# A change to a kernel

A Trainium2 kernel in raw Bass. Each change is traced through the code before it is run; then its result is given, and at the end why.

## The inputs

From the reference program:

~~~python
D_MODEL = 1024
BATCH = 1
SEQ = 256
DEPTH = 2
HEAD_DIM = 64
MLA_HEADS = 8
MLA_Q_RANK = 256
MLA_KV_RANK = 128
MLA_NOPE = 64
MLA_ROPE = 32
MLA_V = 64
DSA_HEADS = 4
IDX_HEADS = 8
IDX_DIM = 32
DSA_TOPK_MAX = 256
DIL_CONFIGS = ((128, 1), (512, 4), (2048, 16))
DIL_HEADS = 4
MIX_WIDTH = (MLA_HEADS + DSA_HEADS + DIL_HEADS) * HEAD_DIM
ROPE_THETA = 500000.0
ROT_HEAD_DIMS = HEAD_DIM // 4
ROT_IDX_DIMS = IDX_DIM // 4
Q_BLOCK = 128
N_GROUPS = 4
EXPERTS_PER_GROUP = 8
TOP_K_IN_GROUP = 2
EXPERT_HIDDEN = 256
DEEPNORM_ALPHA = (2.0 * DEPTH) ** 0.25
DEEPNORM_BETA = (8.0 * DEPTH) ** -0.25
LN_EPS = 1e-5
RMS_EPS = 1e-6
NEG_INF = -1e30
IN_SPLITS = (MLA_Q_RANK, MLA_KV_RANK, MLA_ROPE,
             DSA_HEADS * HEAD_DIM, HEAD_DIM, HEAD_DIM,
             IDX_HEADS * IDX_DIM, IDX_DIM, IDX_HEADS,
             3 * len(DIL_CONFIGS) * DIL_HEADS * HEAD_DIM)
IN_COLS = sum(IN_SPLITS)
GRID_W = 64
CTX_LEN = 256
N_MIXERS = 3
D_FF = 4 * D_MODEL
GLA_HEADS = 4
def setup_inputs(seed=0):
    out = dict(first_inputs(seed))
    for name, value in second_inputs(seed + 1).items():
        if name != "x":
            out[name + "_2"] = value
    return out
def setup_inputs(seed=0):
    import zlib
    import numpy as np
    out = dict(_drawn_inputs(seed))
    spreads = {}
    factors = {'mla_q_norm': 8.0,
     'mla_kv_norm': 8.0,
     'router_group_b': 8.0,
     'router_expert_b': 7.84,
     'gla_b_a2_2': 5.053,
     'gla_norm_2': 23.309,
     'ssd_conv_b_2': 8.0,
     'ssd_d_2': 8.0,
     'ssd_norm_2': 27.277}
    for name, (base, spread) in spreads.items():
        noise = np.random.default_rng([zlib.crc32(name.encode()), seed]).standard_normal(out[name].shape)
        drawn = base * np.exp(spread * noise) if base else spread * noise
        out[name] = __import__('jax').numpy.asarray(drawn.astype(out[name].dtype))
    for name, factor in factors.items():
        out[name] = (out[name] * factor).astype(out[name].dtype)
    return out
~~~

## The kernel

This version passes the check below. Parts that the changes do not touch are left out, as marked.

~~~python
import math
from contextlib import ExitStack
import numpy as np
import concourse.bass as bass
from concourse import mybir
F32 = mybir.dt.float32
F32R = mybir.dt.float32r
I32 = mybir.dt.int32
ALU = mybir.AluOpType
ACT = mybir.ActivationFunctionType
AX = mybir.AxisListType.X
P = 128
D = 1024
KT = D // P
SEQ = 256
# ... lines 16 to 27 left out
CHUNK = 512
# ... lines 29 to 32 left out
QUADS, MQ, PAIR = 12, 8, 256
PAIRS = QUADS // 2
STEPS_E = [(0, None), (1, 8), (2, None), (3, 9), (4, None), (5, 10), (6, 11), (7, None)]
TURN_OF = {q: n for n, q in enumerate(q for step in STEPS_E for q in step if q is not None)}
GATHER_IN = {0: 4, 1: 1, 3: 2, 4: 5, 5: 3}
GATHERS = [0] + list(GATHER_IN.values())
MC_IOTA, MC_LT, MC_ONE, MC_E32, MC_OVR, MC_THR, MC_J, MC_PAIR, MC_PQ = 0, 256, 384, 512, 544, 576, 584, 600, 606
# ... lines 40 to 81 left out
class Ring:
# ... lines 83 to 89 left out
    def bank(self, key):
        return self.at[key][0]
    def claim(self, eng, key, l=0, step=0):
        b, i = self.at[key]
        eng.wait_ge(self.empty[b], l * self.uses[b] + (i + 1) + step)
    def filled(self, eng, key, l=0, step=0):
        b, i = self.at[key]
        eng.wait_ge(self.full[b], l * self.uses[b] + (i + 2) + step)
    def read(self, eng, key, l=0, step=0):
# ... lines 99 to 102 left out
    def read_done(self, ins, key):
        ins.then_inc(self.empty[self.at[key][0]], 1)
def plan_block1(full, empty):
# ... lines 106 to 129 left out
    for n, k in enumerate(keys):
# ... lines 131 to 137 left out
    for a, o in STEPS_E:
        r.plan(("gu", a), 4)
        if o is not None:
# ... lines 141 to 145 left out
        if o is not None:
            r.plan(("hT", o), 7)
        for n in range(2):
            r.plan(("d", a, n), (6 if o is None else 4) + n)
        if o is not None:
# ... lines 151 to 156 left out
def block1(nc, io, c, XA, W, WLO, next_landed, dram_ada):
    X = XA[:, 0:TT, :]
    with ExitStack() as ctx:
        place = [ctx]
        def sb(name, shape, dt=F32):
            return place[0].enter_context(nc.sbuf_tensor(name, shape, dt))
        def sem(name):
            return ctx.enter_context(nc.semaphore(name))
        ident, tab = c["ident"], c["tab"]
        bank = c["banks"]
# ... lines 167 to 175 left out
        M8 = sb("M8", [P, 8])
        DW = sb("DW", [P, 3, TT, 3, 4])
        RT = sb("RT", [P, 6, TT, NROUT])
        BN = sb("BN", [P, TT, 2, 6])
        MV = sb("MV", [P, TT, 2])
# ... lines 181 to 186 stand in the diff
        with ExitStack() as low:
            XTH = low.enter_context(nc.sbuf_tensor("XTH", [P, KT, SEQ], F32R))
            XTL = low.enter_context(nc.sbuf_tensor("XTL", [P, KT, SEQ], F32R))
        QT = sb("QT", [P, 2, 4, SEQ])
# ... lines 191 to 193 left out
        with ExitStack() as low:
            WDH0 = low.enter_context(nc.sbuf_tensor("WDH0", [P, KT, CHUNK], F32R))
# ... lines 196 to 205 left out
        with ExitStack() as low:
            WDH = [WDH0, low.enter_context(nc.sbuf_tensor("WDH1", [P, KT, CHUNK], F32R))]
        CQT = sb("CQT", [P, 3, SEQ])
        O = sb("O", [P, TT, D])
# ... lines 210 to 216 left out
        WC = sb("WC", [P, 4, 2, D])
# ... lines 218 to 226 left out
        SELG = sb("SELG", [P, TT, PAIR], F32R)
        DG = sb("DG", [P, 2, 2, TT, P])
        ranked = DG[:].rearrange("p a s t n -> p (a s t n)")[:, 0:5 * NEXP].rearrange("p (b e) -> p b e", e=NEXP)
        MS, MS2 = ranked[:, 0:2], ranked[:, 2:5]
# ... lines 231 to 238 stand in the diff
        empty = [sem(f"a_empty{b}") for b in range(8)]
        r = plan_block1(full, empty)
        w_in = [sem(f"a_dense_landed{s}") for s in range(2)]
# ... lines 242 to 264 left out
        hot_rdy = sem("a_hot_experts")
        slot_rdy, wsel_rdy = sem("a_slots"), sem("a_pair_weights")
        diag_rdy = sem("a_diagonals")
        ids_rdy = sem("a_overflow_ids")
# ... lines 269 to 274 stand in the diff
        arow = sem("a_ada_rows")
        ctx_in = sem("a_context_rows")
        vec_in, cond_rdy = sem("a_condition_vectors"), sem("a_condition_ready")
        arow_st, acol_in = sem("a_ada_rows_stored"), sem("a_ada_columns")
# ... lines 279 to 288 left out
        block = ctx.enter_context(nc.Block())
# ... lines 290 to 295 left out
        def chunk_src(l, n, half):
            if n < N_IN:
                c0, c1 = n * CHUNK, min(IN_COLS, (n + 1) * CHUNK)
# ... lines 299 to 307 left out
            n0 = (n - MIX0) * CHUNK
            src = io["w_o"].rearrange("l (k p) n -> l p k n", p=P)[bass.ds(l, 1), :, 4 * half:4 * half + 4, n0:n0 + CHUNK]
            return one(src), WD[:, n % 2, 4 * half:4 * half + 4, :]
        def width(n):
            return min(CHUNK, IN_COLS - n * CHUNK)
# ... lines 313 to 315 left out
        def _(sp):
            for s in full + empty + used + [combined]:
                sp.sem_inc(s, 1)
            sp.sem_inc(start, 1)
            with sp.Fori(0, DEPTH, 1) as l:
                for n in range(MIX0):
                    if n >= 2:
                        r.filled(sp, last_use[n - 2], l)
                    else:
                        sp.wait_ge(used[0], l * QUADS + 1)
# ... lines 326 to 330 left out
                for u in range(12):
                    for half in range(2):
                        r.filled(sp, free[2 * u + half] if u < 3 else ("ada", u - 3), l)
                        sp.dma_start(ada_half(u, half), one(ada_src[bass.ds(l, 1), :, 4 * half:4 * half + 4, u * CHUNK:(u + 1) * CHUNK])
# ... lines 335 to 341 left out
                def load(q, k):
                    sp.wait_ge(used[k], l * QUADS + (TURN_OF[q] + 1))
                    if q == 0:
                        sp.nop(nofuse=True)
# ... lines 346 to 352 left out
                sp.nop(nofuse=True)
                load(0, 0)
                for q in range(1, MQ):
                    for k in range(3):
                        load(q, k)
            sp.wait_ge(used[0], DEPTH * QUADS + 1)
            for n, key in enumerate(list(after)[0:SLOTS]):
                for half in range(2):
                    sp.dma_start(W[:, n, 4 * half:4 * half + 4, 0:after[key].width],
                                 after[key].src[:, 4 * half:4 * half + 4, :]).then_inc(next_landed[n], 16)
        @block.gpsimd
        def _(pool):
            pool.wait_ge(start, 1)
            pool.dma_start(c["vecs"][:, :, 0], io["c_2"][0].rearrange("(k p) -> p k", p=P), allow_slow_non_contiguous=True).then_inc(vec_in, 16)
            pool.dma_start(c["vecs"][:, :, 1], io["c_ctx_2"].rearrange("(k p) -> p k", p=P), allow_slow_non_contiguous=True).then_inc(vec_in, 16)
            pool.wait_ge(abias_zero, 1)
            pool.wait_ge(w_in[1], 32)
            pool.dma_start(MASK[:], io["masks"]).then_inc(mask_in, 16)
            pool.dma_start(RC[:], io["route"]).then_inc(mask_in, 16)
            pool.dma_start(XA[:, 2:4, :], io["ctx_2"][0].rearrange("(t p) n -> p t n", p=P)).then_inc(ctx_in, 16)
            with pool.Fori(0, DEPTH, 1) as l:
                lay = bass.ds(l, 1)
                pool.wait_ge(w_in[1], l * 16 * NCH + 32)
                pool.nop(nofuse=True)
                pool.wait_ge(x_ready, 2 * TT * l + TT)
                pool.nop(nofuse=True)
                for j in range(4):
                    pool.dma_start(ABIAS[32 * j:32 * j + 2],
                                   io["ada_b_2"].rearrange("l (n j x) -> l j n x", j=4, x=P)[lay, j].partition_broadcast(2).rearrange("p o n x -> p (o n) x")
                                   ).then_inc(abias_in, 16)
                pool.dma_start(GN[:, 0:QR].unsqueeze(1), io["mla_q_norm"][lay, :].partition_broadcast(P)).then_inc(consts_in, 16)
                pool.dma_start(GN[:, QR:QR + KVR].unsqueeze(1), io["mla_kv_norm"][lay, :].partition_broadcast(P)).then_inc(consts_in, 16)
# ... lines 385 to 392 left out
                for n, name in enumerate(("ln1_g", "ln1_b")):
                    pool.dma_start(LN[:, n, :].unsqueeze(1), io[name][lay, :].partition_broadcast(P)).then_inc(ln_in, 16)
                pool.wait_ge(arow, l + 1)
                pool.nop(nofuse=True)
# ... lines 397 to 400 left out
                pool.nop(nofuse=True)
# ... lines 402 to 408 left out
                for t in range(TT):
                    pool.wait_ge(xh_done, TT * l + t + 1)
                    pool.nop(nofuse=True)
                    last = nc.gpsimd.tensor_tensor(XL[:, t], X[:, t, :].rearrange("p (n k) -> p k n", k=KT), XH[:, t].bitcast(F32),
                                                   ALU.subtract)
                last.then_inc(xl_done, 1)
                pool.wait_ge(x_ready, 2 * TT * l + 2 * TT)
                pool.nop(nofuse=True)
                for n, name in enumerate(("ln2_g", "ln2_b")):
# ... lines 418 to 420 left out
        def _(pe):
            pe.wait_ge(start, 1)
            def turn(l, key, blocks, step=P):
                r.claim(pe, key, l)
                pe.nop(nofuse=True)
                for j, src in enumerate(blocks):
# ... lines 427 to 513 left out
            def project(l, n, t):
# ... lines 515 to 520 left out
                for k in range(KT):
                    if t == 0 and k % 2 == 0:
                        pe.wait_ge(u_lo, l * PER + 4 * (n - 1) + k // 2 + 1)
                        pe.nop(nofuse=True)
                    hi, lo = WDH[n % 2][:, k, 0:w], WDL[:, n % 2, k, 0:w]
                    for z, (x, a) in enumerate(((XTH, hi), (XTL, hi), (XTH, lo))):
# ... lines 527 to 532 left out
            def ranks(l):
# ... lines 534 to 536 left out
                pe.nop(nofuse=True)
                keep_busy(key, 4)
                pe.wait_ge(hot_rdy, l + 1)
                pe.nop(nofuse=True)
                before, ones = RC[:, MC_LT:MC_LT + P], RC[:, MC_ONE:MC_ONE + P]
# ... lines 542 to 544 left out
            def gather(l, j):
                if j == 0:
                    r.claim(pe, ("ga", 0, 0), l)
                    pe.nop(nofuse=True)
                    keep_busy(("ga", 0, 0), 4)
                pe.wait_ge(selg_rdy, l * PAIRS + (GATHERS.index(j) + 1))
                for half in range(4):
                    key = ("ga", j, half)
                    r.claim(pe, key, l)
                    for k in (2 * half, 2 * half + 1):
                        for t in range(TT):
                            for part, x in enumerate((XH, XL)):
# ... lines 557 to 560 left out
            def weights_landed(l, k, i):
                per = 64 if k == 2 else 128
                done = [q for q in TURN_OF if TURN_OF[q] <= TURN_OF[i]]
                pe.wait_ge(landed[k], l * (32 * MQ + per * (QUADS - MQ)) + sum(32 if q < MQ else per for q in done))
            def gate_up(l, a, o, between):
                quads = (a,) if o is None else (a, o)
# ... lines 567 to 569 left out
                for q in quads:
                    key = ("gu", q)
                    xg = XG[0 if q < MQ else 1]
                    for part in range(2):
# ... lines 574 to 581 left out
                        if part == 0:
                            last.then_inc(used[0], 1)
                            if between is not None and q == a:
# ... lines 585 to 588 left out
            def rows(l):
                for n in range(2):
# ... lines 591 to 593 left out
                    for s in range(2):
                        for t in range(TT):
                            c0 = (2 * s + t) * P
                            last = nc.tensor.matmul(bank[r.bank(key)][:, c0:c0 + P], RC[:, MC_ONE:MC_ONE + P],
                                                    DG[:, n, s, t, :], start=True, stop=True)
                    r.fill_done(last, key)
            def turn_hidden(l, i):
                r.read(pe, ("gu", i), l)
                turn(l, ("hT", i), [H[i // MQ][:, f, :] for f in range(2)])
            def down(l, i):
                r.read(pe, ("hT", i), l)
                weights_landed(l, 2, i)
                for n in range(2):
                    key = ("d", i, n)
                    r.claim(pe, key, l)
                    for f in range(2):
                        for g in range(4):
                            last = nc.tensor.matmul(bank[r.bank(key)][32 * g:32 * g + 32, :],
                                                    H[i // MQ][:, f, 32 * g:32 * g + 32],
                                                    WC[:, g, f, n * CHUNK:(n + 1) * CHUNK], start=(f == 0), stop=(f == 1))
                    r.fill_done(last, key)
                pe.drain().then_inc(used[2], 1)
            def combine(l, i):
                pe.wait_ge(swt_rdy, l * QUADS + (TURN_OF[i] + 1))
                for n in range(2):
                    r.read(pe, ("d", i, n), l)
                for t in range(TT):
                    for n in range(2):
# ... lines 622 to 629 stand in the diff
                    last.then_inc(combined, 1)
                else:
                    pe.drain().then_inc(combined, 1)
            with pe.Fori(0, DEPTH, 1) as l:
                for n in range(N_IN):
                    w = min(CHUNK, IN_COLS - n * CHUNK)
# ... lines 636 to 702 left out
                for n in range(2):
                    m = MIX0 + n
                    pe.wait_ge(w_in[m % 2], l * 16 * NCH + 32 * (m // 2) + 32)
                    for t in range(TT):
                        dense(l, ("mix", n, t), [XT[:, k, t * P:(t + 1) * P] for k in range(KT)],
                              [WD[:, m % 2, k, :] for k in range(KT)], CHUNK)
# ... lines 709 to 722 left out
                for a, o in STEPS_E:
# ... lines 724 to 727 left out
                    if o is not None:
# ... lines 729 to 739 left out
        def _(act):
            act.wait_ge(start, 1)
            def copy(l, key, dst, src, func=ACT.Copy):
                r.filled(act, key, l)
                r.read_done(nc.scalar.activation(dst, src, func), key)
# ... lines 745 to 775 left out
            with act.Fori(0, DEPTH, 1) as l:
# ... lines 777 to 780 left out
                for h in range(2):
                    nc.scalar.activation(XTH[:, 4 * h:4 * h + 4, :], XT[:, 4 * h:4 * h + 4, :], ACT.Copy).then_inc(xt_hi, 1)
                def high_weights(n):
                    act.wait_ge(w_in[n % 2], l * 16 * NCH + 32 * (n // 2) + 32)
                    act.nop(nofuse=True)
                    for q in range(4):
                        nc.scalar.activation(WDH[n % 2][:, 2 * q:2 * q + 2, 0:width(n)], WD[:, n % 2, 2 * q:2 * q + 2, 0:width(n)],
                                             ACT.Copy).then_inc(u_hi, 1)
# ... lines 789 to 802 left out
                for t in range(TT):
                    key = ("cT", t)
                    copy(l, key, CQT[:, :, t * P:(t + 1) * P], bank[r.bank(key)][:, 0:384].rearrange("p (k n) -> p k n", k=3))
                for n in range(2):
                    for t in range(TT):
                        key = ("q", n, t)
                        copy(l, key, QM[:, t, n * 384:(n + 1) * 384], bank[r.bank(key)][:, 0:384])
                for n in range(2):
                    for t in range(TT):
# ... lines 812 to 814 left out
                        nc.scalar.activation(KM[:, t, 4 * n:4 * n + 4, 0:NOPE], b[:, :, 0:NOPE], ACT.Copy)
                        r.read_done(nc.scalar.activation(
                            VM[:, t, 256 * n:256 * n + 256].rearrange("p (h d) -> p h d", h=4), b[:, :, NOPE:], ACT.Copy), key)
                for t in range(TT):
                    for h in range(2):
                        key = ("qiT", t, h)
                        copy(l, key, QIT[0:IDX_D, 4 * h:4 * h + 4, t * P:(t + 1) * P],
                             bank[r.bank(key)][0:IDX_D, :].rearrange("p (h n) -> p h n", h=4))
                copy(l, ("kiT",), KIT[:], bank[r.bank(("kiT",))][0:IDX_D, 0:SEQ])
                for t in range(TT):
                    n = (t + 1) * P
                    per = 4 if t == 0 else 2
                    for j in range(IDX_H // per):
                        key = ("rel", t, j)
                        copy(l, key, (REL0, REL)[t][:, j * per:(j + 1) * per, 0:n],
                             bank[r.bank(key)][:, 0:per * n].rearrange("p (h n) -> p h n", h=per), ACT.Relu)
                group_copies(l, 0)
                def weights_of(u):
                    n = (u % 2 + 1) * P
                    act.wait_ge(smax, l * 12 + (u + 1))
                    for h in range(4):
                        last = nc.scalar.activation(PR[:, u % 3, h, 0:n], PR[:, u % 3, h, 0:n], ACT.Exp,
                                                    bias=MX[:, u, h:h + 1], scale=1.0, accum_out=SM[:, u, h:h + 1])
                    last.then_inc(pexp, 1)
                weights_of(0)
                for u in range(12):
# ... lines 841 to 847 left out
                    if t == 0:
                        key = ("pT", u, 0)
                        copy(l, key, PT[:, 0, :, 0:P], bank[r.bank(key)][:, :].rearrange("p (h n) -> p h n", h=4))
                    else:
                        for j in range(2):
                            key = ("pT", u, j)
                            copy(l, key, PT[:, 1, 2 * j:2 * j + 2, :], bank[r.bank(key)][:, :].rearrange("p (h n) -> p h n", h=2))
# ... lines 855 to 860 left out
                def high_rows(l, t):
                    act.wait_ge(x_ready, 2 * TT * l + TT + t + 1)
                    nc.scalar.activation(XH[:, t], X[:, t, :].rearrange("p (n k) -> p k n", k=KT), ACT.Copy).then_inc(xh_done, 1)
# ... lines 864 to 875 left out
                for n, rdy in enumerate((slot_rdy, wsel_rdy)):
                    act.wait_ge(rdy, l + 1)
                    for s in range(2):
                        for t in range(TT):
                            by = SLOT[:, s, t:t + 1] if n == 0 else ST[:, 36 + 2 * s + t:37 + 2 * s + t]
                            last = nc.scalar.activation(DG[:, n, s, t, :], ident[:], ACT.Copy, scale=by)
                    last.then_inc(diag_rdy, 1)
                def overflow_load(q, k, ids, on):
                    act.wait_ge(used[k], l * QUADS + (TURN_OF[q] + 1))
                    act.nop(nofuse=True)
# ... lines 886 to 889 left out
                def silu(q):
                    key = ("gu", q)
                    r.filled(act, key, l)
                    nc.scalar.activation(SG[q // MQ][:], bank[r.bank(key)][:, 0:EH], ACT.Silu).then_inc(silu_rdy, 1)
                def turned(q):
# ... lines 895 to 901 stand in the diff
                            act.wait_ge(ids_rdy, l + 1)
                            act.nop(nofuse=True)
                        tiles = [4 * (o - MQ) + g for g in range(4)]
                        ids = [nc.scalar.value_load(OVI[0:1, j:j + 1], min_val=0, max_val=NEXP - 1) for j in tiles]
# ... lines 906 to 909 left out
                    if o is not None:
                        silu(o)
                    if a == 0:
                        for n in range(2):
                            key = ("row", n)
                            copy(l, key, ROW[:, 2 * n:2 * n + 2, :], bank[r.bank(key)][:, :].rearrange("p (s n) -> p s n", s=2))
                    turned(a)
                    if o is not None:
                        turned(o)
                    if o is not None:
                        overflow_load(o, 2, ids, on)
                    outputs(a)
                    if o is not None:
                        act.wait_ge(combined, l * QUADS + (TURN_OF[o] + 1))
# ... lines 924 to 930 left out
        def _(v):
            v.wait_ge(start, 1)
            TMP = [PR[:, 0, :, :].rearrange("p h n -> p (h n)"), PR[:, 1, :, :].rearrange("p h n -> p (h n)")]
            def rope(src, heads, half, f0):
# ... lines 935 to 940 left out
                v.nop(nofuse=True)
# ... lines 942 to 947 left out
                nc.vector.tensor_tensor(x1, tmp[0], tmp[1], ALU.subtract)
                return nc.vector.tensor_tensor(x2, tmp[2], tmp[3], ALU.add)
            def add_out(l, key, t, n):
                xs = X[:, t, n * CHUNK:(n + 1) * CHUNK]
                r.filled(v, key, l)
                r.read_done(nc.vector.scalar_tensor_tensor(xs, xs, ALPHA, bank[r.bank(key)][:, :], ALU.mult, ALU.add), key)
                v.drain()
                nc.vector.bn_stats(BN[:, t, n, :], xs)
            def layer_norm(l, nth, t):
# ... lines 957 to 961 left out
                v.nop(nofuse=True)
                nc.vector.scalar_tensor_tensor(X[:, t, :], X[:, t, :], MV[:, t, 0:1], LN[:, 0, :], ALU.subtract, ALU.mult)
                v.wait_ge(sq_out, 5 * l + 2 * nth + t + 1)
                v.nop(nofuse=True)
# ... lines 966 to 969 left out
            def soften(l, u):
# ... lines 971 to 977 left out
                for j in range(t + 1):
                    key = ("s", u, j)
                    r.filled(v, key, l)
                    r.read_done(nc.vector.scalar_tensor_tensor(
# ... lines 982 to 985 left out
                nc.vector.tensor_reduce(MX[:, u, :], PR[:, u % 3, :, 0:n], AX, ALU.max)
                v.drain()
                nc.vector.tensor_scalar(MX[:, u, :], MX[:, u, :], -1.0, None, ALU.mult).then_inc(smax, 1)
            def take_out(l, u):
# ... lines 990 to 993 left out
                if 2 <= g < 5:
                    return r.read_done(nc.vector.tensor_copy(OG[:, t, g - 2, :], src), key)
# ... lines 996 to 999 left out
                r.read_done(nc.vector.tensor_tensor(
                    O[:, t, c0:c0 + 256].rearrange("p (h d) -> p h d", h=4), src.rearrange("p (h d) -> p h d", h=4),
                    bc(ST[:, 24:28], 2, HD), ALU.mult), key)
            def gathered(l, j, half):
                key = ("ga", j, half)
                r.filled(v, key, l)
                r.read_done(nc.vector.tensor_copy(XG[j // 4][:, 2 * half:2 * half + 2, :],
                                                  bank[r.bank(key)][:, :].rearrange("p (k n) -> p k n", k=2)), key)
            def gather_selector(l, j):
                iota = RC[:, MC_IOTA:MC_IOTA + PAIR]
                for t in range(TT):
                    nc.vector.tensor_scalar(SELT[:, t, :], iota, SLOTP[:, j, t:t + 1], None, ALU.is_equal)
                v.drain()
                for t in range(TT):
                    last = nc.vector.scalar_tensor_tensor(SELG[:, t, :], iota, SLOTP[:, j, TT + t:TT + t + 1], SELT[:, t, :],
# ... lines 1015 to 1025 stand in the diff
                rank = bank[r.bank(key)][:, 0:TT * NEXP].rearrange("p (t e) -> p t e", t=TT)
                count = bank[r.bank(key)][:, TT * NEXP:(TT + 1) * NEXP]
                nc.vector.tensor_tensor(NGT, bc(count, 2, 7), bc(RC[:, MC_THR:MC_THR + 7], 1, NEXP), ALU.is_gt)
                nc.vector.tensor_tensor(RS[:, 0], rank, bc(RC[:, MC_E32:MC_E32 + NEXP], 1, TT), ALU.add)
                v.drain()
                nc.vector.tensor_reduce(OV[:, 0, :], NGT, AX, ALU.add)
                v.drain()
                nc.vector.tensor_tensor_scan(OV[:, 1, :], RC[:, MC_ONE:MC_ONE + NEXP], OV[:, 0, :], 0.0, ALU.mult, ALU.add)
                v.drain()
                nc.vector.tensor_tensor(OV[:, 2, :], OV[:, 1, :], OV[:, 0, :], ALU.subtract)
                v.drain()
                nc.vector.scalar_tensor_tensor(OV[:, 3, :], OV[:, 2, :], 32.0, RC[:, MC_OVR:MC_OVR + NEXP], ALU.mult, ALU.add)
                v.drain()
                r.read_done(nc.vector.scalar_tensor_tensor(RS[:, 1], rank, 32.0, bc(OV[:, 3, :], 1, TT), ALU.is_ge, ALU.mult), key)
# ... lines 1040 to 1044 left out
                nc.vector.tensor_reduce(SLOT[:], RSEL[:], AX, ALU.add).then_inc(slot_rdy, 1)
                v.drain()
                nc.vector.tensor_tensor(SLOTP[:], bc(SLOT[:].rearrange("p s t -> p (s t)"), 1, PAIRS),
                                        bc(RC[:, MC_PAIR:MC_PAIR + PAIRS], 2, 2 * TT), ALU.subtract)
                v.drain()
            def overflow_ids(l):
                j16 = RC[0:1, MC_J:MC_J + 16]
# ... lines 1052 to 1055 left out
                nc.vector.tensor_reduce(IDF[:, 0:16], IDC, AX, ALU.add)
                v.drain()
                nc.vector.tensor_scalar(IDF[:, 0:16], IDF[:, 0:16], NEXP - 1.0, None, ALU.min)
                v.drain()
                nc.vector.tensor_copy(OVI[:], IDF[:]).then_inc(ids_rdy, 1)
            v.drain().then_inc(x_ready, TT)
            nc.vector.memset(ST[:, 9:10], 1.0).then_inc(sq_in, 1)
            nc.vector.memset(ABIAS[:], 0.0).then_inc(abias_zero, 1)
            v.wait_ge(mask_in, 32)
            v.wait_ge(ctx_in, 16)
            with v.Fori(0, DEPTH, 1) as l:
                def low_weights(n):
                    for q in range(4):
                        v.wait_ge(u_hi, l * PER + 4 * (n - 1) + q + 1)
                        v.nop(nofuse=True)
                        nc.vector.tensor_tensor(WDL[:, n % 2, 2 * q:2 * q + 2, 0:width(n)], WD[:, n % 2, 2 * q:2 * q + 2, 0:width(n)],
                                                WDH[n % 2][:, 2 * q:2 * q + 2, 0:width(n)].bitcast(F32), ALU.subtract).then_inc(u_lo, 1)
                for h in range(2):
                    v.wait_ge(xt_hi, 2 * l + h + 1)
                    v.nop(nofuse=True)
                    nc.vector.tensor_tensor(XTL[:, 4 * h:4 * h + 4, :], XT[:, 4 * h:4 * h + 4, :], XTH[:, 4 * h:4 * h + 4, :].bitcast(F32),
                                            ALU.subtract)
# ... lines 1078 to 1081 left out
                for t in range(TT):
                    for j, (c0, c1) in enumerate(((C_CQ, C_CKV), (C_CKV, C_KPE))):
# ... lines 1084 to 1092 left out
                for t in range(TT):
                    for j, (c0, c1) in enumerate(((C_CQ, C_CKV), (C_CKV, C_KPE))):
# ... lines 1095 to 1130 left out
                def index_best(t, rounds):
                    sc, mask, n = index_span(t)
                    for _ in range(rounds):
                        nc.vector.max(M8[:], sc)
                        v.drain()
                        nc.vector.match_replace(sc, M8[:], sc, TAKEN)
                        v.drain()
                def index_mask(t):
                    sc, mask, n = index_span(t)
                    nc.vector.tensor_scalar(sc, sc, 0.5 * TAKEN, NEG, ALU.is_gt, ALU.mult)
# ... lines 1141 to 1148 left out
                for u in range(12):
# ... lines 1150 to 1153 left out
                    r.read_done(nc.vector.tensor_tensor(AROW[:, u, :], bank[r.bank(key)][:, 0:P], ABIAS[:, u, :], ALU.add), key)
# ... lines 1155 to 1167 left out
                    if u == 9:
# ... lines 1169 to 1172 left out
                        nc.vector.tensor_tensor(DW[:, 0], bc(DW[:, 2, :, 0, :], 2, 3),
                                                MX[:, 4:10, :].rearrange("p (g t) h -> p t g h", g=3), ALU.subtract).then_inc(dilm, 1)
                    if u == 10:
# ... lines 1176 to 1178 left out
                        nc.vector.tensor_reduce(DW[:, 2, :, 0, :], DW[:, 0].rearrange("p t g h -> p t h g"), AX, ALU.add)
# ... lines 1180 to 1199 left out
                for t in range(TT):
                    key = ("rout", t)
                    r.filled(v, key, l)
                    r.read_done(nc.vector.tensor_tensor(RT[:, 0, t, :], bank[r.bank(key)][:, 0:NROUT], RB[:], ALU.add), key)
# ... lines 1204 to 1214 left out
                nc.vector.tensor_reduce(gmax, lg, AX, ALU.max)
                nc.vector.tensor_reduce(best1, le4, AX, ALU.max)
# ... lines 1217 to 1223 left out
                nc.vector.tensor_reduce(gone, ghot, AX, ALU.max)
                nc.vector.tensor_reduce(one_of, hot1, AX, ALU.max)
# ... lines 1226 to 1230 left out
                nc.vector.tensor_tensor(RT[:, 1, :, 0:GROUPS], lg, bc(gmax, 2, GROUPS), ALU.subtract).then_inc(rexp_in, 1)
                v.drain()
                nc.vector.tensor_reduce(best2, rest, AX, ALU.max)
                v.wait_ge(arow_st, l * 64 + 64)
                v.nop(nofuse=True)
# ... lines 1236 to 1239 left out
                nc.vector.tensor_tensor(best1, best2, best1, ALU.subtract)
# ... lines 1241 to 1244 left out
                nc.vector.tensor_reduce(one_of, hot2, AX, ALU.max)
                nc.vector.tensor_reduce(ST[:, 18:20], best1, AX, ALU.add).then_inc(rexp_in, 1)
# ... lines 1247 to 1256 left out
                nc.vector.tensor_reduce(ST[:, 32:34], RT[:, 1, :, 0:GROUPS], AX, ALU.add)
# ... lines 1258 to 1270 left out
                def hidden(q):
                    key = ("gu", q)
                    v.wait_ge(silu_rdy, l * QUADS + (TURN_OF[q] + 1))
# ... lines 1274 to 1284 stand in the diff
                    if o is not None:
                        hidden(o)
                    if a == 0:
# ... lines 1288 to 1296 stand in the diff
                            gathered(l, GATHER_IN[a], half)
                    if a + 1 in GATHER_IN:
                        gather_selector(l, GATHER_IN[a + 1])
                for t in range(TT):
# ... lines 1301 to 1303 left out
def setup(nc, io, c, X):
    ident, snake, ramp, tab = c["ident"], c["snake"], c["ramp"], c["tab"]
    with ExitStack() as ctx:
        def sb(name, shape, dt=F32):
            return ctx.enter_context(nc.sbuf_tensor(name, shape, dt))
# ... lines 1309 to 1314 left out
        angles_in = ctx.enter_context(nc.semaphore("setup_positions_loaded"))
        loaded = ctx.enter_context(nc.semaphore("setup_loaded"))
        reduced = ctx.enter_context(nc.semaphore("setup_reduced"))
        block = ctx.enter_context(nc.Block())
# ... lines 1319 to 1328 left out
        def _(v):
# ... lines 1330 to 1338 left out
            nc.vector.tensor_scalar(turns[:], turns[:], big, None, ALU.subtract)
# ... lines 1340 to 1358 left out
def constants(nc, ctx):
    def sb(name, shape):
        return ctx.enter_context(nc.sbuf_tensor(name, shape, F32))
    c = {"ident": sb("ident", [P, P]), "snake": sb("snake_perm", [P, P]), "ramp": sb("ramp", [P, 8]),
         "tab": sb("tab", [P, 2, TT, NFREQ]), "cond": sb("cond", [P, KT, 32]), "vecs": sb("vecs", [P, KT, 2]), "acols": sb("acols", [P, DEPTH, 4, KT, 2])}
    c["banks"] = [ctx.enter_context(nc.psum_tensor(f"bank{b}", [P, 512], F32)) for b in range(8)]
# ... lines 1365 to 1377 left out
ADA = 6 * D
class Stage:
    def __init__(self, src, width, last):
        self.src, self.width, self.last = src, width, last
# ... lines 1382 to 1524 left out
def block2(nc, io, c, XA, W, WLO, landed, dram_cum, dram_ada):
    with ExitStack() as ctx:
        def sb(name, shape, dt=F32):
            return ctx.enter_context(nc.sbuf_tensor(name, shape, dt))
        def sem(name):
            return ctx.enter_context(nc.semaphore(name))
        ident, snake, bank = c["ident"], c["snake"], c["banks"]
# ... lines 1532 to 1540 left out
        NGC = sb("NGC", [P, 2 * KT])
# ... lines 1542 to 1551 left out
        with ExitStack() as mlp:
            def ml(name, shape, dt=F32R):
                return mlp.enter_context(nc.sbuf_tensor(name, shape, dt))
# ... lines 1555 to 1748 left out
        def _(sp):
# ... lines 1750 to 1752 left out
            for n, key in enumerate(order):
# ... lines 1754 to 1769 left out
                if n >= SLOTS and old == ("gg", 1):
                    for a in range(2):
                        for s in range(2):
                            sp.dma_start(MB[:, a, s, :], dram_ada[0, s, (2 + 3 * a) * D:(3 + 3 * a) * D].partition_broadcast(P)).then_inc(mb_in, 16)
        @block.gpsimd
        def _(pool):
# ... lines 1776 to 1786 left out
            def gains_load():
                pool.wait_ge(x_rdy, X_LN[1])
                for a in range(2):
                    pool.dma_start(MB[:, a, 0, :], dram_ada[1, 0, (2 + 3 * a) * D:(3 + 3 * a) * D].partition_broadcast(P)).then_inc(mb2_in, 16)
            def low_piece(p):
                pool.wait_ge(g_hi, p + 1)
                nc.gpsimd.tensor_tensor(gp_low(p), gp_raw(p), gp_high(p).bitcast(F32), ALU.subtract).then_inc(g_lo, 1)
# ... lines 1794 to 1834 left out
        def _(pe):
# ... lines 1836 to 1972 left out
            def head_pre(h):
# ... lines 1974 to 1980 left out
                for z in range(2):
                    key = ("A", h, z)
                    r.claim(pe, key)
                    for ch in range(4):
                        sl = slice(ch * P, (ch + 1) * P)
# ... lines 1986 to 2204 left out
        def _(act):
            act.wait_ge(start, 1)
            def copy(key, dst, src, func=ACT.Copy, **kw):
                r.filled(act, key)
                r.read_done(nc.scalar.activation(dst, src, func, **kw), key)
# ... lines 2210 to 2221 left out
            def split(tag, s, lay, kind, high, js=range(4)):
                sl = slice(s * SEQ, (s + 1) * SEQ)
                for j in js:
# ... lines 2225 to 2231 left out
                    nc.scalar.activation(high[:, 2 * j:2 * j + 2, sl], UT[:, 2 * j:2 * j + 2, sl], ACT.Copy).then_inc(high_done, 1)
            def high_parts(i, q0, q1):
                for q, (kind, b, *rest) in tuple(enumerate(STEPS_F))[q0:q1]:
# ... lines 2235 to 2239 left out
                    nc.scalar.activation(piece_view(WPH, q), piece_src(i, q), ACT.Copy).then_inc(hi_done, 1)
# ... lines 2241 to 2244 left out
            def high_piece(p):
# ... lines 2246 to 2250 left out
                nc.scalar.activation(gp_high(p), gp_raw(p), ACT.Copy).then_inc(g_hi, 1)
# ... lines 2252 to 2306 left out
            def out_high(k):
                key = ("uT", "o0", k)
                r.filled(act, key)
                nc.scalar.activation(XHO[:, k, :], bank[r.bank(key)][:, :], ACT.Copy, scale=GGAIN[:, k % 2:k % 2 + 1]).then_inc(go_hi, 1)
# ... lines 2311 to 2355 left out
            nc.scalar.activation(PHI[:, 2, :, 0:2 * SH], W[:, n % SLOTS, :, 0:2 * SH], ACT.Copy).then_inc(dt_hi, 1)
            split("m1", 1, 1, 0, XHI)
            def conv_high(m):
# ... lines 2359 to 2363 left out
                nc.scalar.activation(PHI[:, m % 3], W[:, n % SLOTS, :, (m % 4) * P:(m % 4 + 1) * P], ACT.Copy).then_inc(conv_hi, 1)
# ... lines 2365 to 2446 left out
            def turned_out(g):
# ... lines 2448 to 2450 left out
                for q in range(2):
                    k = 2 * g + q
                    last = nc.scalar.activation(XTOK[:, 2 + q, g * SEQ:(g + 1) * SEQ], b[:, q * SEQ:(q + 1) * SEQ], ACT.Copy,
                                                scale=NGC[:, k:k + 1])
# ... lines 2455 to 2476 left out
        def _(v):
# ... lines 2478 to 2487 left out
            def normalize(nsq, t0, t1):
# ... lines 2489 to 2492 left out
                for t in range(t0, t1):
                    nc.vector.tensor_scalar(XA[:, t, :], XA[:, t, :], MV[:, t, 0:1], ST[:, 32 + t:33 + t],
                                            ALU.subtract, ALU.mult).then_inc(x_rdy, 1)
# ... lines 2496 to 2500 left out
            def lows(s, high, low, done, first):
                sl = slice(s * SEQ, (s + 1) * SEQ)
                for j in range(4):
                    v.wait_ge(high_done, first + 4 * s + j + 1)
                    nc.vector.tensor_tensor(low[:, 2 * j:2 * j + 2, sl], UT[:, 2 * j:2 * j + 2, sl], high[:, 2 * j:2 * j + 2, sl].bitcast(F32),
                                            ALU.subtract).then_inc(done, 1)
            def residual(name, args, nt, a, nsq, scale=None, between=None):
                v.wait_ge(*((mb_in, 64) if name == "gy" else (mb2_in, 32)))
                for n in range(2):
                    sl = slice(n * CHUNK, (n + 1) * CHUNK)
# ... lines 2511 to 2536 left out
            def low_part(i, q):
                v.wait_ge(hi_done, 64 * i + q + 1)
                nc.vector.tensor_tensor(piece_view(WPL, q), piece_src(i, q), piece_view(WPH, q).bitcast(F32),
                                        ALU.subtract).then_inc(lo_done, 1)
            def ffn(i, nt):
# ... lines 2542 to 2556 left out
                def sums(b, n):
                    if nt == 2 and b < NB - 1:
                        return
                    sl = slice(n * CHUNK, (n + 1) * CHUNK)
# ... lines 2561 to 2755 left out
            for lay, kind, n in ((0, 2, 0), (1, 0, 1), (1, 2, 2)):
                shift, scale = acols[:, lay, kind], acols[:, lay, kind + 1]
# ... lines 2758 to 2775 left out
            nc.vector.tensor_tensor(WLO[:, n, :, 0:2 * SH], W[:, n, :, 0:2 * SH], PHI[:, 2, :, 0:2 * SH].bitcast(F32),
                                    ALU.subtract).then_inc(dt_lo, 1)
# ... lines 2778 to 2781 left out
            def conv_low(m):
                w = (slice(None), number[("sc", m // 4)] % SLOTS, slice(None), slice((m % 4) * P, (m % 4 + 1) * P))
                v.wait_ge(conv_hi, m + 1)
                nc.vector.tensor_tensor(WLO[w], W[w], PHI[:, m % 3].bitcast(F32), ALU.subtract).then_inc(conv_lo, 1)
# ... lines 2786 to 2915 left out
            nc.vector.tensor_reduce(ST[:, 2:4], RMS[:], AX, ALU.add).then_inc(rms_rdy, 1)
# ... lines 2917 to 2937 left out
def hybrid_kernel(nc, io, out):
    with ExitStack() as ctx:
# ... lines 2940 to 2944 left out
        landed = [ctx.enter_context(nc.semaphore(f"b_weights_landed{s}")) for s in range(SLOTS)]
        X = XA[:, 0:TT, :]
# ... lines 2947 to 2953 left out
        stored = ctx.enter_context(nc.semaphore("stored"))
# ... lines 2955 to 2974 left out
~~~

## The check

Each version is built for the chip and then run in the instruction-level simulator with its race detector on. The run must end, and the outputs must be finite and agree with the reference within bounds. A version can fail by a data race, a semaphore race, a deadlock, NaN or inf, wrong values, a read of memory that it has not written, or a refusal by the build. The simulator fills memory that was never written with NaN and refuses most reads of bytes that still belong to an earlier tile.

## Change 1, to the kernel above

~~~diff
--- before.py
+++ after.py
@@ -181,6 +181,9 @@
         LN = sb("LN", [P, 2, D])
         RC = sb("RC", [P, MC_COLS])
         OVI = sb("OVI", [1, 32], I32)
+        with ExitStack() as low:
+            YLO = low.enter_context(nc.sbuf_tensor("YLO", [P, D], F32R))
+            SWT = low.enter_context(nc.sbuf_tensor("SWT", [P, 2, SEQ], F32))
         ABIAS = sb("ABIAS", [P, 12, P])
         place[0] = ExitStack()
         U = sb("U", [P, TT, IN_COLS])
@@ -231,8 +234,9 @@
         ROW = sb("ROW", [P, 4, SEQ])
         SG = [sb(f"SG{s}", [P, EH]) for s in range(2)]
         H = [sb(f"H{s}", [P, 2, P]) for s in range(2)]
-        Y = sb("Y", [P, D])
-        SWT = sb("SWT", [P, 2, SEQ])
+        Y = sb("Y", [P, D], F32R)
+        HOT = sb("HOT", [P, 2, SEQ], F32R)
+        WCOL = M8[:, 0:2]
         NGT = SWT[:].rearrange("p s n -> p (s n)")[:, 0:7 * NEXP].rearrange("p (e m) -> p e m", m=7)
         after = plan_chunks(io)
         full = [sem(f"a_full{b}") for b in range(8)]
@@ -269,6 +273,7 @@
         selg_rdy = sem("a_gather_selector")
         silu_rdy = sem("a_silu")
         swt_rdy = sem("a_scatter_selector")
+        y_high = sem("a_expert_rows_high_part")
         combined = sem("a_quad_combined")
         start = sem("a_counters_started")
         abias_zero, abias_in = sem("a_ada_bias_cleared"), sem("a_ada_bias")
@@ -622,8 +627,10 @@
                         key = ("y", t, n)
                         if i == 0:
                             r.claim(pe, key, l)
-                        last = nc.tensor.matmul(bank[r.bank(key)][:, :], SWT[:, 0, t * P:(t + 1) * P], Y[:, n * CHUNK:(n + 1) * CHUNK],
-                                                start=(i == 0), stop=(i == MQ - 1), skip_group_check=True)
+                        for z, y in enumerate((Y, YLO)):
+                            last = nc.tensor.matmul(bank[r.bank(key)][:, :], HOT[:, TURN_OF[i] % 2, t * P:(t + 1) * P],
+                                                    y[:, n * CHUNK:(n + 1) * CHUNK], start=(i == 0 and z == 0),
+                                                    stop=(i == MQ - 1 and z == 1), skip_group_check=True)
                         if i == MQ - 1:
                             r.fill_done(last, key)
                 if i != MQ - 1:
@@ -895,7 +902,12 @@
                     key = ("hT", q)
                     copy(l, key, H[q // MQ][:], bank[r.bank(key)][:, 0:2 * P].rearrange("p (f n) -> p f n", f=2))
                 def outputs(q):
-                    copy(l, ("d", q, 0), Y[:, 0:CHUNK], bank[r.bank(("d", q, 0))][:, :])
+                    b = TURN_OF[q] % 2
+                    act.wait_ge(swt_rdy, l * QUADS + (TURN_OF[q] + 1))
+                    for n in range(2):
+                        r.filled(act, ("d", q, n), l)
+                        nc.scalar.activation(Y[:, n * CHUNK:(n + 1) * CHUNK], bank[r.bank(("d", q, n))][:, :], ACT.Copy,
+                                             scale=WCOL[:, b:b + 1]).then_inc(y_high, 1)
                 for a, o in STEPS_E:
                     if o is not None:
                         if o == MQ:
@@ -1015,11 +1027,15 @@
                                                           ALU.is_equal, ALU.add)
                 last.then_inc(selg_rdy, 1)
             def scatter_selector(l, i):
-                pq = RC[:, MC_PQ + i:MC_PQ + i + 1]
+                pq, b = RC[:, MC_PQ + i:MC_PQ + i + 1], TURN_OF[i] % 2
                 for s in range(2):
                     nc.vector.scalar_tensor_tensor(SWT[:, s, :], ROW[:, s, :], pq, ROW[:, 2 + s, :], ALU.is_equal, ALU.mult)
                 v.drain()
-                nc.vector.tensor_tensor(SWT[:, 0, :], SWT[:, 0, :], SWT[:, 1, :], ALU.add).then_inc(swt_rdy, 1)
+                nc.vector.tensor_tensor(SWT[:, 0, :], SWT[:, 0, :], SWT[:, 1, :], ALU.add)
+                v.drain()
+                nc.vector.tensor_reduce(WCOL[:, b:b + 1], SWT[:, 0, :], AX, ALU.add)
+                nc.vector.tensor_scalar(HOT[:, b, :], SWT[:, 0, :], 0.0, None, ALU.is_gt)
+                v.drain().then_inc(swt_rdy, 1)
             def slots(l):
                 key = ("rank",)
                 r.filled(v, key, l)
@@ -1274,11 +1290,15 @@
                     r.read_done(nc.vector.tensor_tensor(H[q // MQ][:], SG[q // MQ][:].rearrange("p (n f) -> p f n", f=2),
                                                         bank[r.bank(key)][:, EH:2 * EH].rearrange("p (n f) -> p f n", f=2), ALU.mult), key)
                 def outputs(q):
-                    key = ("d", q, 1)
-                    r.filled(v, key, l)
-                    r.read_done(nc.vector.tensor_copy(Y[:, CHUNK:], bank[r.bank(key)][:, :]), key)
+                    b = TURN_OF[q] % 2
+                    for n in range(2):
+                        key, sl = ("d", q, n), slice(n * CHUNK, (n + 1) * CHUNK)
+                        v.wait_ge(y_high, l * 2 * QUADS + 2 * TURN_OF[q] + n + 1)
+                        v.nop(nofuse=True)
+                        r.read_done(nc.vector.scalar_tensor_tensor(YLO[:, sl], bank[r.bank(key)][:, :], WCOL[:, b:b + 1],
+                                                                   Y[:, sl].bitcast(F32), ALU.mult, ALU.subtract), key)
                 def scatter(q):
-                    v.wait_ge(combined, l * QUADS + (TURN_OF[q] + 1))
+                    v.wait_ge(combined, l * QUADS + max(TURN_OF[q], 1))
                     scatter_selector(l, q)
                 for a, o in STEPS_E:
                     hidden(a)
@@ -1288,9 +1308,10 @@
                         for n in range(2):
                             r.read(v, ("row", n), l)
                     scatter(a)
+                    if o is not None:
+                        scatter(o)
                     outputs(a)
                     if o is not None:
-                        scatter(o)
                         outputs(o)
                     if a in GATHER_IN:
                         for half in (1, 3):
~~~

### Trace

1. The hunks, in order.
- Hunk 1: `YLO` [P, D] F32R and `SWT` [P, 2, SEQ] F32 are allocated after `OVI` inside `with ExitStack() as low:`, which closes before `ABIAS` and `U` are allocated.
- Hunk 2: `Y` becomes F32R; new `HOT` [P, 2, SEQ] F32R; `WCOL = M8[:, 0:2]`; `NGT` views the new `SWT`.
- Hunk 3: new semaphore `y_high`.
- Hunk 4: `combine` issues two matmuls per bank `("y", t, n)`, stationary `HOT[:, TURN_OF[i] % 2, ...]`, moving `Y` then `YLO`.
- Hunk 5: ScalarE `outputs` waits on `swt_rdy`, writes both halves of `Y` scaled by `WCOL`, increments `y_high`, and no longer calls `read_done`.
- Hunk 6: `scatter_selector` writes `WCOL[:, b]` and `HOT[:, b]`; the `swt_rdy` increment moves to a drain.
- Hunk 7: VectorE `outputs` waits on `y_high`, writes `YLO`, releases both `d` banks; the `combined` wait in `scatter` loosens.
- Hunk 8: `scatter(o)` moves ahead of `outputs(a)`.

2. Aliasing from hunk 1. `YLO` is 1024 × 4 = 4096 bytes per partition and `SWT` is 2 × 256 × 4 = 2048. Once `low` closes, `ABIAS` (12 × 128 × 4 = 6144 bytes) is allocated next. 4096 + 2048 = 6144: `ABIAS` can cover exactly these bytes, with `YLO` over `ABIAS[:, 0:8]` and `SWT` over `ABIAS[:, 8:12]`. `U` then lies above. Net growth is nil, since `HOT` takes the place of the old `SWT`.

3. Is `ABIAS` dead when the expert phase writes those bytes? Its reader is VectorE: `tensor_tensor(AROW[:, u, :], bank[...][:, 0:P], ABIAS[:, u, :], ALU.add)`, in the `u` loop ahead of routing. The writers of `SWT`, `NGT` and `YLO` are VectorE instructions later in the same layer, with `v.drain()` calls in between. Within a layer the reads end before the overwrite.

4. Is `ABIAS` restored for layer 1? `nc.vector.memset(ABIAS[:], 0.0)` stands before `v.Fori` and runs once. In each layer the pool DMA writes only `ABIAS[32 * j:32 * j + 2]`: partitions 0, 1, 32, 33, 64, 65, 96, 97. It is issued after `pool.wait_ge(x_ready, 2 * TT * l + TT)`. For l = 1 that is 6, reached by VectorE's closing layer norms of layer 0, after its last `outputs`. The last PE read of `YLO` is `combine(7)`, whose `fill_done` gates `add_out` ahead of those norms. The DMA is thus ordered after every layer-0 use of the bytes.

5. The read in layer 1. `ABIAS[:, u, :]` is read on all 128 partitions. Eight were rewritten under the name `ABIAS`. The other 120 were last written in layer 0 as `YLO` (all 128 partitions, both halves) and as `SWT`. Before the change those partitions kept the memset zeros under their own name. Now the read at l = 1, u = 0 takes bytes whose last writer is `YLO`. No printed line clears `ABIAS` again inside the loop; lines 1078 to 1153 are partly left out, but the single `abias_zero` handshake lies outside both loops. The values would be finite and probably land in unused rows of `AROW`, yet the check refuses such a read of bytes that belong to another tile. This is a finding.

6. First writes under the new names. `NGT` is written in `slots` before its `tensor_reduce`. `SWT[:, s, :]` is written whole before the add. `YLO[:, sl]` is written for both n before `combine`: `r.read(pe, ("d", i, n), l)` follows the bank release, which now hangs on the `YLO` write, itself after `y_high`. Lines 99 to 102 are left out; the old code used `read` in this way for `Y`.

7. Turns. `TURN_OF`: 0→0, 1→1, 8→2, 2→3, 3→4, 9→5, 4→6, 5→7, 10→8, 6→9, 11→10, 7→11. `HOT[:, b]` written at turn T was last read by combine T−2. `combined` starts at 1, so combine T−2 done means T. The wait `max(T, 1)` gives: T = 0 needs 1, T = 1 needs 1, T = 2 needs 2 (combine 0), T = 11 needs 11 (combine 9). At l = 1, T = 0 needs 13, all of layer 0. The increments ride on a drain or on the last matmul, and matmuls complete in order. The double buffer holds.

8. `WCOL[:, b]`. ScalarE reads it at turn T−2; VectorE waited on `y_high` for that turn in `outputs` before writing turn T? In step (1, 8): `scatter(1)` T = 1, `scatter(8)` T = 2 overwrites b = 0, whose `outputs(0)` came earlier. In steps (5, 10), (6, 11): turns 7, 8, then 9, 10, each pair finished before the next. `M8` is otherwise used in `index_best`, on VectorE and far earlier. The drain carrying `swt_rdy` also covers VectorE's own later read as a pointer scalar.

9. Overwriting `Y` and `YLO`. ScalarE `outputs(o)` has `act.wait_ge(combined, ... TURN_OF[o] + 1)`, combine T−1 done. `outputs(a)` formerly rested on `r.filled` of the `d` bank, and now also on `swt_rdy`. The fill of `("d", a, n)` by PE after combine T−1 depends on the PE order in lines 724 to 739, left out; the old `Y` write by ScalarE had that same single guard, `r.filled(act, key, l)`, which is kept. `YLO` follows `y_high`, so it inherits the order.

10. `y_high` counts: 24 per layer, from 0; turn 0 waits 1, 2; turn 11 waits 23, 24; l = 1 starts at 25. ScalarE's read of a `d` bank finishes before VectorE's; on other banks they do not collide. Each `d` bank still gets one `read_done`.

11. Deadlock. `scatter(o)` at turn T+1 needs `combined` ≥ T+1, that is combine T−1, whose `outputs` VectorE issued in the previous step. ScalarE's `swt_rdy` wait needs `scatter(a)`; at a = 0 that needs `hidden(0)` and the `row` copies, which ScalarE issues before `outputs`. At other steps it needs `silu` of a and o, also earlier. No cycle forms.

12. Operands and values. Both matmul operands are F32R, written by engines into F32R tensors; M = 128, N = 512. The `scalar_tensor_tensor` has one PSUM input, with SBUF inputs from partition 0. `start` is set only on the first matmul of each `y` bank. A slot holds one token, so the row sum of `SWT[:, 0, :]` is its weight and `is_gt 0` its indicator; `Y + YLO` equals the weighted row.

13. Weighing. Semaphores, counts and values close. The riskiest access is the layer-1 read of `ABIAS[:, u, :]` on partitions last written as `YLO` and `SWT`, met on every schedule if the released bytes are reused as step 2 computes. The exact match of 6144 bytes suggests a deliberate overlay, and a simulator that tracks ownership loosely would let it pass because those rows go unused. The forecast is a refused read of another tile's bytes in layer 1.

Verdict before the run: it reads memory that it has not written, or goes out of bounds (chance of passing: 40 in 100).

### Result

The version read memory that it had not written, or went out of bounds.

~~~text
RuntimeError: Attempt to read data for sbuf tensor ABIAS (id: 40) accessed memory that's potentially conflicting with
  - YLO (line 185, 
~~~

## Trying a fix

Step 5 found this: the message's `ABIAS` read, conflicting with `YLO` from line 185, is the layer-1 `AROW` add on 120 partitions that the four bias DMAs skip. The message is cut after `YLO`. A repair must clear `ABIAS` per layer, between the last `YLO` use and those DMAs.

~~~diff
--- before.py
+++ after.py
@@ -378,4 +378,6 @@
             with pool.Fori(0, DEPTH, 1) as l:
                 lay = bass.ds(l, 1)
+                pool.wait_ge(abias_zero, l + 2)
+                pool.nop(nofuse=True)
                 pool.wait_ge(w_in[1], l * 16 * NCH + 32)
                 pool.nop(nofuse=True)
@@ -1081,4 +1083,6 @@
             v.wait_ge(ctx_in, 16)
             with v.Fori(0, DEPTH, 1) as l:
+                v.drain()
+                nc.vector.memset(ABIAS[:], 0.0).then_inc(abias_zero, 1)
                 def low_weights(n):
                     for q in range(4):
~~~

The memset rewrites all of `ABIAS` after `add_out` has waited for the final `y` fills, hence after PE's last `YLO` read. The first clear makes `abias_zero` 1 and the loop makes it l + 2, so each bias DMA follows its clear. VectorE waits for nothing from Pool between layers, so no cycle appears. No space is added. The remaining risk is a second fault in left-out orderings or the precision of the split. Chance of passing: 83 in 100.

The patched version passed the check.

The pass confirms the diagnosis and shows no second fault in the simulator; the patched version was not run on a chip. The printed message names neither the layer nor the instruction; both follow from the printed order of the writes. The patch cures the fault and keeps the overlay and the whole change. The forecast's "must" is too strict: a clear in each layer is one repair, and giving `YLO` and `SWT` bytes that `ABIAS` does not share would also end the conflict, if the space allows it. That `add_out` waits for the last `y` fills before the clear rests on left-out lines 1301 to 1303, which the forecast states as fact. The clear in layer 0 repeats the opening one, and the bias DMAs now also wait for VectorE's clear in each layer.

## Why change 1 failed

The deciding rule comes from the check: the simulator refuses most reads under one name of bytes last written under another. In the earlier kernel no printed tensor overlaid `ABIAS`, so the zeros of the one memset before `v.Fori` survived into layer 1.

On a chip the 120 partitions would carry stale residuals into `AROW`; whether those rows reach an output depends on lines left out, so harm is unsettled (not run).

The trace in hindsight. Step 5 decided it, resting on the byte count of step 2 and the single memset of step 4. The failing run refutes the doubt of step 13 about loose ownership tracking; the overlap with `SWT` follows from the byte count but is not shown in the printed message. Step 4 rested on left-out layer-norm lines for the `x_ready` order, the doubt of step 13 on the guess of step 5 that the `AROW` rows go unused, step 6 on the unseen `read`, and step 9 on the unseen PE order. The patched version keeps those lines, and the simulator found no race there.

To carry over. When a change allocates tensors in a scope that closes just before another allocation, check whether the overlaid tensor was initialised once outside a loop and only partly rewritten inside it; once the other tensors have been written there, most later reads need every byte that they read rewritten under the overlaid tensor's own name, or the tensors need separate bytes.
